# A change to a kernel

A Trainium2 kernel in Tile for eight cores. Each change is traced through the code before it is run; then its result is given, and at the end why.

## The inputs

From the reference program:

~~~python
D_MODEL = 1024
BATCH = 1
SEQ = 1024
DEPTH = 1
RET_HEADS = 4
RET_HD = 64
GDN_HEADS = 4
GDN_HD = 128
HG_HEADS = 4
HG_HD = 64
RET_W = RET_HEADS * RET_HD
GDN_W = GDN_HEADS * GDN_HD
HG_W = HG_HEADS * HG_HD
MIX_W = RET_W + GDN_W + HG_W
CHUNK = 64
CONV_W = 4
ROPE_BASE = 10000.0
N_GROUPS = 4
EXP_PER_GROUP = 8
N_EXPERTS = N_GROUPS * EXP_PER_GROUP
TOP_K = 2
D_EXPERT = 512
MOE_BLOCK = 256
EPS = 1e-6
_SPLITS = (RET_W,) * 4 + (GDN_W,) * 3 + (GDN_HEADS, GDN_HEADS, GDN_W) + (HG_W,) * 4
IN_W = sum(_SPLITS)
_SPLIT_IDX = tuple(int(v) for v in np.cumsum(_SPLITS)[:-1])
kernel_name = 'hybrid_ret_gdn_hgrn2_hmoe'
_drawn_inputs = setup_float32
def setup_float32(seed: int = 0) -> dict:
    key = jax.random.key(0)
    ks = jax.random.split(key, 20)
    f32 = jnp.float32
    def nrm(k, shape, scale):
        return jax.random.normal(k, shape, f32) * scale
    return {
        'x': nrm(ks[0], (BATCH, SEQ, D_MODEL), 1.0),
        'w_in': nrm(ks[1], (DEPTH, D_MODEL, IN_W), D_MODEL ** -0.5),
        'w_out': nrm(ks[2], (DEPTH, MIX_W, D_MODEL), MIX_W ** -0.5),
        'gdn_conv': nrm(ks[3], (DEPTH, CONV_W, 3 * GDN_W), CONV_W ** -0.5),
        'gdn_a_log': jnp.log(jax.random.uniform(ks[4], (DEPTH, GDN_HEADS), f32, 1.0, 16.0)),
        'gdn_dt_bias': nrm(ks[5], (DEPTH, GDN_HEADS), 0.5) - 2.0,
        'ret_norm': 1.0 + nrm(ks[6], (DEPTH, RET_W), 0.02),
        'gdn_norm': 1.0 + nrm(ks[7], (DEPTH, GDN_HD), 0.02),
        'hgrn_norm': 1.0 + nrm(ks[8], (DEPTH, HG_W), 0.02),
        'hgrn_lower_bounds': nrm(ks[9], (DEPTH, HG_W), 0.5),
        'attn_norm': 1.0 + nrm(ks[10], (DEPTH, D_MODEL), 0.02),
        'ffn_norm': 1.0 + nrm(ks[11], (DEPTH, D_MODEL), 0.02),
        'router_group': nrm(ks[12], (DEPTH, D_MODEL, N_GROUPS), D_MODEL ** -0.5),
        'router_expert': nrm(ks[13], (DEPTH, D_MODEL, N_EXPERTS), D_MODEL ** -0.5),
        'w_gate': nrm(ks[14], (DEPTH, N_EXPERTS, D_MODEL, D_EXPERT), D_MODEL ** -0.5),
        'w_up': nrm(ks[15], (DEPTH, N_EXPERTS, D_MODEL, D_EXPERT), D_MODEL ** -0.5),
        'w_down': nrm(ks[16], (DEPTH, N_EXPERTS, D_EXPERT, D_MODEL), D_EXPERT ** -0.5),
        'final_norm': 1.0 + nrm(ks[17], (D_MODEL,), 0.02),
    }
def setup_float32(seed=0):
    import zlib
    import numpy as np
    out = dict(_drawn_inputs(seed))
    spreads = {}
    factors = {'ret_norm': 16.064,
     'gdn_norm': 13.272,
     'hgrn_norm': 18.575,
     'final_norm': 8.275,
     'ffn_norm': 4.179}
    for name, (base, spread) in spreads.items():
        noise = np.random.default_rng([zlib.crc32(name.encode()), seed]).standard_normal(out[name].shape)
        drawn = base * np.exp(spread * noise) if base else spread * noise
        out[name] = jnp.asarray(drawn.astype(out[name].dtype))
    for name, factor in factors.items():
        out[name] = (out[name] * factor).astype(out[name].dtype)
    return out
def setup_inputs():
    return {k: jnp.asarray(v).astype(jnp.bfloat16) for k, v in setup_float32(0).items()}
~~~

## The kernel

This version passes the check below. Parts that the changes do not touch are left out, as marked.

~~~python
import math
import numpy as np
# ... lines 3 to 8 stand in the diff
OP = mybir.AluOpType
AX = mybir.AxisListType
G8 = [list(range(8))]
EPS = 1e-6
NB = 4
CW = 1026
def input_shard_spec():
    ex = (None, ("core_a", "core_b", "hbm"), None, None)
    return {"w_gate": ex, "w_up": ex, "w_down": ex}
def _tables():
    s = np.arange(128)
    t = np.arange(128)
    incl = (s[:, None] <= t[None, :]).astype(np.float32)
    lev = []
    for b in (1, 2, 4, 8, 16, 32, 64):
        m = (s[:, None] // (2 * b) == t[None, :] // (2 * b)) & ((s[:, None] // b) % 2 == 0) & ((t[None, :] // b) % 2 == 1)
        lev.append(m.astype(np.float32))
    perm = np.zeros((128, 64), np.float32)
    for i in range(32):
        perm[i + 32, i] = -1.0
        perm[i, i + 32] = 1.0
    reset = np.tile((np.arange(512) % 32 != 0).astype(np.float32), (128, 1))
    same16 = s[:, None] // 16 == t[None, :] // 16
    m0 = (same16 & (s[:, None] <= t[None, :])).astype(np.int32).view(np.float32)
    m1 = ((s[:, None] // 32 == t[None, :] // 32) & ((s[:, None] // 16) % 2 == 0) & ((t[None, :] // 16) % 2 == 1)).astype(np.int32).view(np.float32)
    bm = (s[:, None] // 32 == np.arange(4)[None, :]).astype(np.float32)
    iota = np.tile(np.arange(128, dtype=np.float32), (128, 1))
    off = {}
    def pack(**parts):
# ... lines 38 to 41 left out
        return np.concatenate(list(parts.values()), 1)
    const = pack(incl=incl, mb=np.where(incl > 0, 0.0, -1e30).astype(np.float32), perm=perm, m0=m0, m1=m1, iota=iota)
    constb = pack(bm=bm, lev=np.concatenate(lev, 1), reset=reset).astype(ml_dtypes.bfloat16)
    heads = []
    for h in range(4):
        lg = math.log(1.0 - 2.0 ** (-5.0 - h))
        d = np.where(incl > 0, np.exp(lg * np.maximum(t[None, :] - s[:, None], 0)), 0.0) * 64 ** -0.5
        zc = np.ones((128, 128))
        zc[:, :64] = (np.exp(lg * (127.0 - s)) * 64 ** -0.5)[:, None]
        xi = np.zeros((128, 512))
        xi[:64] = np.exp(lg * ((np.arange(512) % 128) + 1.0))[None]
        gn = np.tile(np.exp(lg * 128 * np.arange(5))[None], (128, 1))
        heads.append(np.concatenate([d, zc, xi, gn], 1))
# ... lines 55 to 57 left out
    for hf in range(2):
# ... lines 59 to 63 left out
        halves.append(a)
    halves = np.stack(halves).astype(np.float32)
    return const, constb, off, heads, halves
def kernel(tc, ins, outs):
    _body(tc, ins, outs, None)
def _body(tc, ins, outs, probe):
    from contextlib import ExitStack
    nc = tc.nc
    v, a, g, pe, sy = nc.vector, nc.scalar, nc.gpsimd, nc.tensor, nc.sync
# ... lines 73 to 79 left out
    NC_, NH, NV = const_np.shape[1], heads_np.shape[2], halves_np.shape[2]
    pid = sy.partition_id()
# ... lines 82 to 90 left out
    P = st.enter_context(tc.sbuf_pool(name="main", bufs=1))
    D = st.enter_context(tc.tile_pool(name="dram", bufs=1, space=bass.MemoryType.DRAM))
    a_small = st.enter_context(tc.sbuf_pool(name="small", bufs=1))
    def cs(t, k, n=None):
        o, w = off[k]
        return t[:, o:o + (n or w)]
    a.preload_act_table_set("natural_log_exp_and_others")
    x = ins["x"]
    w_in = ins["w_in"]
    wo = P.tile([128, 4, 2, 1024], BF, name="wo")
    A = st.enter_context(tc.sbuf_pool(name="arena", bufs=1))
    M1_ctx = ExitStack()
    M1 = M1_ctx.enter_context(tc.sbuf_pool(name="mix1", bufs=1))
    Mx_ctx = ExitStack()
    M = Mx_ctx.enter_context(tc.sbuf_pool(name="mix", bufs=1))
    TM = Mx_ctx.enter_context(tc.sbuf_pool(name="tmp", bufs=3))
    xs = A.tile([128, 4, 1024], BF, name="xs", offset=32800)
    idb = P.tile([128, 3, 128], BF, name="idb")
    sy.dma_start(out=idb[:], in_=idb_d[:, :].rearrange("p (a b) -> p a b", a=3))
    for tt in range(4):
        e, hh = ((sy, half), (a, halfa))[tt % 2]
        e.dma_start(out=xs[:, tt, :], in_=x[0, bass.ds(hh * 512 + tt * 128, 128), :])
    rowa = a_small.tile([8, 128], BF, name="rowa")
    g.dma_start(out=rowa[:], in_=ins["attn_norm"][0, :].rearrange("(k p) -> k p", p=128))
# ... lines 115 to 118 left out
    g.dma_start(out=flag[:], in_=flag_d[bass.ds(halfg, 1), :].to_broadcast([128, 1]))
    g.dma_start(out=xh[:], in_=x[0, bass.ds(halfg * 508, 4), :])
    hp = P.tile([128, 2], BF, name="hp")
    for i in range(3):
        g.dma_start(out=rows[16 + 4 * i:20 + 4 * i, :], in_=ins["gdn_conv"][0, :, bass.ds(i * 512 + hg * 128, 128)])
    g.dma_start(out=rows[8:16, :], in_=ins["ffn_norm"][0, :].rearrange("(k p) -> k p", p=128))
    g.dma_start(out=rows[28:29, :], in_=ins["gdn_norm"][:, :])
    g.dma_start(out=hp[:, 0:1], in_=ins["gdn_a_log"][:, bass.ds(hg, 1)].to_broadcast([128, 1]))
    g.dma_start(out=hp[:, 1:2], in_=ins["gdn_dt_bias"][:, bass.ds(hg, 1)].to_broadcast([128, 1]))
    rrow = a_small.tile([1, 128], BF, name="rrow")
    g.dma_start(out=rrow[:, 0:64], in_=ins["ret_norm"][:, bass.ds(hg * 64, 64)])
    g.dma_start(out=rrow[:, 64:128], in_=ins["hgrn_norm"][:, bass.ds(hg * 64, 64)])
    W = A.tile([128, 8, CW], BF, name="W", offset=0)
    cols = [(1536, 128, 128), (1024, 128, 0), (512, 64, 896), (3592, 64, 960), (2560, 1, 1024), (2564, 1, 1025), (2048, 128, 256),
            (256, 64, 512), (3336, 64, 576), (0, 64, 384), (3080, 64, 448), (2568, 128, 640), (768, 64, 768), (3848, 64, 832)]
    for c0, w, o in cols:
        sy.dma_start(out=W[:, :, o:o + w], in_=w_in[0, :, bass.ds(c0 + h * w, w)].rearrange("(k p) c -> p k c", p=128))
    K = P.tile([128, NC_], F32, name="K")
    sy.dma_start(out=K[:], in_=const_d[:, :])
    Kb = P.tile([128, constb_np.shape[1]], BF, name="Kb")
    sy.dma_start(out=Kb[:], in_=constb_d[:, :])
    KV = P.tile([128, NV], F32, name="KV")
    sy.dma_start(out=KV[0:64, :], in_=halves_d[bass.ds(half * 64, 64), :])
    KH = P.tile([128, NH], F32, name="KH")
    sy.dma_start(out=KH[:], in_=heads_d[bass.ds(h * 128, 128), :])
# ... lines 144 to 150 stand in the diff
    def late_loads():
        sy.dma_start(out=xo[0:64, :], in_=x[0, bass.ds(pid * 64, 64), :])
        sy.dma_start(out=xo[64:128, :], in_=x[0, bass.ds(pid * 64 + 512, 64), :])
        sy.dma_start(out=wr[:, :, 0:4], in_=ins["router_group"][0, :, :].rearrange("(k p) c -> p k c", p=128))
        sy.dma_start(out=wr[:, :, 4:36], in_=ins["router_expert"][0, :, :].rearrange("(k p) c -> p k c", p=128))
# ... lines 156 to 163 stand in the diff
            load_expert(e)
    w3 = {}
    def load_expert(e):
        for t, n, k in zip(w3[e], ("w_gate", "w_up", "w_down"), (8, 8, 4)):
            src = ins[n][0, e].rearrange("(k p) f -> p k f", p=128)
            for i in range(4):
                sl = slice(i * k // 4, (i + 1) * k // 4)
                sy.dma_start(out=t[:, sl], in_=src[:, sl])
    ident = P.tile([128, 128], F32, name="identf")
    v.tensor_copy(ident[:], idb[:, 0, :])
    ident = ident[:]
    incl = cs(K, "incl")
    eps = P.tile([128, 4], F32, name="eps")
    v.memset(eps[:, 0:1], EPS)
    v.memset(eps[:, 1:2], math.log(128 ** -0.5))
    v.memset(eps[:, 2:3], 1.0)
    v.memset(eps[:, 3:4], 0.0)
    eps_c, lnq_c, one_c, zero_c = (eps[:, i:i + 1] for i in range(4))
    onesf = P.tile([128, 128], F32, name="onesf")
    v.memset(onesf[:], 1.0)
    onesr = P.tile([128, 128], F32R, name="onesr")
    v.tensor_copy(onesr[:], onesf[:])
    bones = P.tile([128, 128], F32, name="bones")
    v.memset(bones[:], 0.0)
    v.memset(bones[0:64, 0:64], 1.0)
# ... lines 189 to 192 left out
    PS = PSctx.enter_context(tc.psum_pool(name="ps", bufs=3))
    PO = PSctx.enter_context(tc.psum_pool(name="po", bufs=1))
    def ps(shape=(128, 512), dt=F32, tag="g"):
        return PS.tile(list(shape), dt, name="ps" + tag, tag=tag)
    def ph_(shape=(128, 512), dt=F32):
        return ps(shape, dt, "h")
    def big(name, w=512, dt=F32):
        return M.tile([128, w], dt, name=name)
    def tmp(dt=F32, w=512, tag="t", p=128):
        return TM.tile([p, w], dt, name=tag, tag=tag, bufs={"t": 4, "cv": 3, "s2": 1, "u": 4}.get(tag, 2))
    def show(name, ap):
        if probe is not None:
            probe(nc, name, ap)
    sq = a_small.tile([128, 8], F32, name="sq")
    hi = A.tile([128, 8, 512], BF, name="xhi", offset=16416)
    lo = A.tile([128, 8, 512], BF, name="xlo", offset=24608)
    pr = ps((128, 32), BF)
    pe.transpose(pr[:, 0:8], rowa[:], idb[0:8, 0, 0:8])
    gc = P.tile([128, 32], F32, name="gc")
    v.tensor_copy(gc[:, 0:8], pr[:, 0:8])
    junk = A.tile([128, 1024], BF, name="junk", offset=40992)
    junkd = A.tile([128, 1024], BF, name="junkd", offset=43040)
    for tt in range(4):
        if tt % 2:
            a.activation(junk[:], xs[:, tt, :], ACT.Square, accum_out=sq[:, tt:tt + 1])
        else:
            v.scalar_tensor_tensor(junkd[:], xs[:, tt, :], 1.0, xs[:, tt, :], op0=OP.mult, op1=OP.mult, accum_out=sq[:, tt:tt + 1])
    for k in range(8):
        pt = ps((128, 512), BF, "gh"[k % 2])
        for tt in range(4):
            pe.transpose(pt[:, tt * 128:(tt + 1) * 128], xs[:, tt, k * 128:(k + 1) * 128], idb[:, 0, :])
        a.activation(hi[:, k, :], pt[:], ACT.Copy, scale=gc[:, k:k + 1])
        v.scalar_tensor_tensor(lo[:, k, :], pt[:], gc[:, k:k + 1], hi[:, k, :], op0=OP.mult, op1=OP.subtract)
    prr = ps((128, 32), BF)
    pe.transpose(prr[:, 0:29], rows[:], idb[0:29, 0, 0:29])
    pe.transpose(prr[:, 30:31], rrow[:], idb[0:1, 0, 0:1])
    v.tensor_copy(gc[:, 8:29], prr[:, 8:29])
    v.tensor_copy(gc[:, 30:31], prr[:, 30:31])
    rs = a_small.tile([128, 4], F32, name="rs")
    a.activation(rs[:], sq[:, 0:4], ACT.Ln, scale=1.0 / 1024, bias=eps_c)
    a.activation(rs[:], rs[:], ACT.Exp, scale=-0.5)
    xhf = M1.tile([4, 1024], F32, name="xhf", tag="craw")
    sqh = a_small.tile([4, 2], F32, name="sqh")
    a.activation(junk[0:4, :], xh[:], ACT.Square, accum_out=sqh[:, 0:1])
    a.activation(sqh[:, 1:2], sqh[:, 0:1], ACT.Ln, scale=1.0 / 1024, bias=eps_c[0:4])
    a.activation(sqh[:, 1:2], sqh[:, 1:2], ACT.Exp, scale=-0.5)
    v.tensor_scalar(xhf[:], xh[:], sqh[:, 1:2], flag[0:4, :], op0=OP.mult, op1=OP.mult)
    R = M1.tile([128, 512], F32, name="R")
    dg = tmp()
    pr2 = ps()
    v.tensor_tensor(dg[:].rearrange("p (a b) -> p a b", a=4), ident.unsqueeze(1).to_broadcast([128, 4, 128]), rs[:].unsqueeze(2).to_broadcast([128, 4, 128]), op=OP.mult)
    pe.matmul(pr2[:], onesf[:], dg[:], start=True, stop=True)
    v.tensor_copy(R[:], pr2[:])
    ph = ps((128, 32))
    for k in range(8):
        pe.transpose(ph[:, k * 4:k * 4 + 4], xhf[:, k * 128:(k + 1) * 128], ident[0:4, 0:4])
# ... lines 249 to 251 left out
    gb = gc[:, 0:8].unsqueeze(2).to_broadcast([128, 8, 4])
    v.tensor_tensor(hft[:], ph[:].rearrange("p (a b) -> p a b", b=4), gb, op=OP.mult)
    v.tensor_copy(hhi[:], hft[:])
    v.tensor_tensor(hlo[:], hft[:], hhi[:], op=OP.subtract)
    raw = M1.tile([128, 3, 516], F32, name="raw")
    def fproj(o, tag):
        p = PO.tile([128, 512], F32, name="pj" + tag, tag=tag) if tag[0] == "o" else ps(tag=tag)
# ... lines 259 to 264 left out
    def conv_in(i):
        p = fproj(i * 128, "g")
        v.tensor_tensor(raw[:, i, 3:515], p[:], R[:], op=OP.mult)
        p = ph_((128, 4))
# ... lines 269 to 274 left out
    for tt in range(4):
        p = ph_((128, 130))
# ... lines 277 to 279 left out
        a.activation(vab[:, tt, :], p[:], ACT.Copy, scale=rs[:, tt:tt + 1])
    conv_in(2)
    def silu(dst, src, gain=None, tag="t"):
        e = tmp(tag=tag)
        v.tensor_scalar(e[:], src, -80.0, None, op0=OP.max)
        a.activation(e[:], e[:], ACT.Exp, scale=-1.0)
        a.activation(e[:], e[:], ACT.Ln, bias=one_c)
        a.activation(e[:], e[:], ACT.Exp, scale=-1.0)
        if gain is None:
            v.tensor_tensor(dst, src, e[:], op=OP.mult)
        else:
            v.scalar_tensor_tensor(dst, src, gain, e[:], op0=OP.mult, op1=OP.mult)
    cq = {}
    def conv(i):
        c = tmp(tag="cv")
        a.activation(c[:], raw[:, i, 0:512], ACT.Copy, scale=gc[:, 16 + 4 * i:17 + 4 * i])
        for j in range(1, 4):
            if i < 2:
                v.scalar_tensor_tensor(c[:], raw[:, i, j:j + 512], gc[:, 16 + 4 * i + j:17 + 4 * i + j], c[:], op0=OP.mult, op1=OP.add)
            else:
                w_ = tmp()
                a.activation(w_[:], raw[:, i, j:j + 512], ACT.Copy, scale=gc[:, 16 + 4 * i + j:17 + 4 * i + j])
                g.tensor_tensor(c[:], c[:], w_[:], op=OP.add)
# ... lines 303 to 305 left out
    def l2norm(i, dst):
        s2 = tmp(F32R, tag="s2")
        a.activation(s2[:], cq[i][:], ACT.Square)
        p = ps()
        pe.matmul(p[:], onesr[:], s2[:], start=True, stop=True)
        rr = tmp()
        a.activation(rr[:], p[:], ACT.Ln, bias=eps_c)
        if i == 0:
            a.activation(rr[:], rr[:], ACT.Exp, scale=-0.5, bias=lnq_c)
        else:
            a.activation(rr[:], rr[:], ACT.Exp, scale=-0.5)
        v.tensor_tensor(kq[:, dst, :], cq[i][:], rr[:], op=OP.mult)
# ... lines 318 to 323 left out
    v.tensor_scalar(sp[:, 0, :], vab[:, :, 128], hp[:, 1:2], None, op0=OP.add)
    v.tensor_scalar(sp[:, 1, :], vab[:, :, 129], -1.0, None, op0=OP.mult)
    v.scalar_tensor_tensor(spa, spz, -1.0, spz, op0=OP.mult, op1=OP.max)
    a.activation(spl, spa, ACT.Exp, scale=-1.0)
    a.activation(spl, spl, ACT.Ln, bias=one_c)
    v.scalar_tensor_tensor(spa, spz, 0.0, spl, op0=OP.max, op1=OP.add)
    nea = a_small.tile([128, 1], F32, name="nea")
    a.activation(nea[:], hp[:, 0:1], ACT.Exp)
# ... lines 332 to 334 left out
    a.activation(beta, sp[:, 3, :], ACT.Exp, scale=-1.0)
    pg = ps((128, 8))
    pe.matmul(pg[:, 0:4], incl, gg, start=True, stop=True)
    pe.matmul(pg[:, 4:8], onesf[:], gg, start=True, stop=True)
# ... lines 339 to 341 left out
    v.tensor_tensor(ekd[:], Gc[:, 4:8], Gc[:, 0:4], op=OP.subtract)
    a.activation(ekd[:], ekd[:], ACT.Exp)
    eGl = a_small.tile([128, 8], F32, name="eGl")
    a.activation(eGl[:], Gc[:], ACT.Exp)
# ... lines 346 to 348 left out
    pG, pB = ps(), ps()
    Df = big("GamT")
    idr4 = ident.unsqueeze(1).to_broadcast([128, 4, 128])
    g.tensor_tensor(dgG[:].rearrange("p (a b) -> p a b", a=4), idr4, Gc[:, 0:4].unsqueeze(2).to_broadcast([128, 4, 128]), op=OP.mult)
    g.tensor_tensor(dgB[:].rearrange("p (a b) -> p a b", a=4), idr4, beta.unsqueeze(2).to_broadcast([128, 4, 128]), op=OP.mult)
    pe.matmul(pG[:], onesf[:], dgG[:], start=True, stop=True)
    pe.matmul(pB[:], onesf[:], dgB[:], start=True, stop=True)
    for tt in range(4):
        sl = slice(tt * 128, tt * 128 + 128)
        v.scalar_tensor_tensor(Df[:, sl], pG[:, sl], Gc[:, tt:tt + 1], cs(K, "mb"), op0=OP.subtract, op1=OP.min)
    eGrow = big("eGrow")
    a.activation(eGrow[:], pG[:], ACT.Exp)
    a.activation(Df[:], Df[:], ACT.Exp)
# ... lines 362 to 405 left out
    for hh in range(2):
# ... lines 407 to 416 left out
    for li in range(1, 7):
        for hh in range(2):
# ... lines 419 to 426 left out
            X = th(f"X{hh}")
# ... lines 428 to 454 left out
    for tp in range(2):
# ... lines 456 to 464 left out
        v.tensor_tensor(QtT[:, sl2].rearrange("p (u t) -> p u t", u=2), qd[:, sl2].rearrange("p (u t) -> p u t", u=2),
                        p[:].rearrange("p (u c t) -> p u c t", u=2, c=2)[:, :, 1, :], op=OP.subtract)
    SP = [None]
    fin = M.tile([128, 192], F32, name="fin")
    for n in range(4):
        sl = slice(n * 128, n * 128 + 128)
        last = n == 3
        p = ps((128, 256))
        if n == 0:
            pe.matmul(p[:, 0:128], kdq[:, n, 0, :], uw[:, n, 0, :], start=True, stop=True)
            pe.matmul(p[:, 128:256], PT[:, sl], ident, start=True, stop=True)
# ... lines 476 to 482 left out
        else:
            s_ = M.tile([128, 256], F32, name=f"SP{n}")
            v.tensor_copy(s_[:], p[:])
            SP.append(s_)
    for i in range(2):
        p = fproj(384 + 128 * i, "h")
        v.tensor_tensor(craw[:, i, :], p[:], R[:], op=OP.mult)
    qe = big("qe")
    rot = M1.tile([64, 2, 512], F32, name="rot", tag="zraw")
    sy.dma_start(out=rot[0:32], in_=craw[32:64])
# ... lines 493 to 495 left out
    for i in range(2):
        g.tensor_tensor(qk[0:64, i, :], craw[0:64, i, :], KV[0:64, 0:512], op=OP.mult)
        g.tensor_tensor(t1[0:64, :], rot[:, i, :], KV[0:64, 512:1024], op=OP.mult)
        g.tensor_tensor(qk[0:64, i, :], qk[0:64, i, :], t1[0:64, :], op=OP.add)
    B = slice(64, 128)
# ... lines 501 to 503 left out
    a.activation(t2[B, :], t2[B, :], ACT.Exp, scale=-1.0)
    a.activation(t2[B, :], t2[B, :], ACT.Ln, bias=one_c[B])
    v.scalar_tensor_tensor(t4[B, :], hfv, 0.0, t2[B, :], op0=OP.min, op1=OP.subtract)
    v.tensor_scalar(t4[B, :], t4[B, :], -10.0, None, op0=OP.max)
    v.tensor_tensor_scan(t3[B, :], cs(Kb, "reset")[B, :], t4[B, :], 0.0, op0=OP.mult, op1=OP.add)
    v.scalar_tensor_tensor(t2[B, :], hfv, 0.0, t2[B, :], op0=OP.max, op1=OP.add)
    kg = qk[B, 1, :]
    a.activation(kg, t2[B, :], ACT.Exp, scale=-1.0)
    e = tmp(tag="u")
    v.tensor_scalar(e[B, :], craw[B, 0, :], -80.0, None, op0=OP.max)
    a.activation(e[B, :], e[B, :], ACT.Exp, scale=-1.0)
    a.activation(e[B, :], e[B, :], ACT.Ln, bias=one_c[B])
    a.activation(e[B, :], e[B, :], ACT.Exp, scale=-1.0)
    qg = qk[B, 0, :]
    v.tensor_tensor(qg, craw[B, 0, :], e[B, :], op=OP.mult)
    show("qkr", qk[:].rearrange("p a b -> p (a b)"))
    show("gcum", t3[B, :])
    E = tmp(tag="u")
    g.tensor_copy(E[0:64, :], KH[0:64, 256:768])
    a.activation(E[B, :], t3[B, :], ACT.Exp)
# ... lines 524 to 527 left out
    g.tensor_tensor(d0[B, :].rearrange("p (n c) -> p n c", c=16), g16, g16[:, :, 7:8].to_broadcast([64, 32, 16]), op=OP.subtract)
    g.tensor_tensor(d1[B, :].rearrange("p (n c) -> p n c", c=32), g32, g32[:, :, 15:16].to_broadcast([64, 16, 32]), op=OP.subtract)
    att = big("att")
    g.memset(att[:], 0.0)
    for lv in range(2):
        qab = M.tile([128, 2, 512], F32, name="qab")
        if lv == 0:
            a.activation(qab[B, 0, :], d0[B, :], ACT.Exp)
            a.activation(qab[B, 1, :], d0[B, :], ACT.Exp, scale=-1.0)
        else:
            v.tensor_scalar(qab[B, 0, :], d1[B, :], 0.0, None, op0=OP.min)
            v.tensor_scalar(qab[B, 1, :], d1[B, :], -1.0, 0.0, op0=OP.mult, op1=OP.min)
            a.activation(qab[B, :, :], qab[B, :, :], ACT.Exp)
        (v if lv else g).tensor_tensor(qab[B], qab[B], qk[B], op=OP.mult)
        p = ph_()
        for tt in range(4):
            sl = slice(tt * 128, tt * 128 + 128)
            pe.matmul(p[:, sl], qab[B, 1, sl], qab[B, 0, sl], start=True, stop=True)
        v.copy_predicated(r4(att[:]), m4(cs(K, ("m0", "m1")[lv])).bitcast(I32), r4(p[:]))
# ... lines 547 to 549 left out
    g.tensor_tensor(d2[B, :].rearrange("p (n c) -> p n c", c=32), g32, g32[:, :, 31:32].to_broadcast([64, 16, 32]), op=OP.subtract)
    a.activation(d2[B, :], d2[B, :], ACT.Exp, scale=-1.0)
# ... lines 552 to 555 left out
    a.activation(egl[B, :], gl[B, :], ACT.Exp)
    cumg = a_small.tile([128, 17], F32, name="cumg")
    v.memset(cumg[B, 0:1], 0.0)
    v.tensor_tensor_scan(cumg[B, 1:17], onesf[B, 0:16], gl[B, :], 0.0, op0=OP.mult, op1=OP.add)
    Fm = a_small.tile([128, 16], F32, name="Fm")
    a.activation(Fm[B, :], cumg[B, 0:16], ACT.Exp)
    v.tensor_copy(Fm[0:64, :].rearrange("p (a b) -> p a b", b=4), KH[0:64, 768:772].unsqueeze(2).to_broadcast([64, 4, 4]))
    qx = big("qx")
    g.tensor_tensor(qx[:].rearrange("p (n c) -> p n c", c=32), qe[:].rearrange("p (n c) -> p n c", c=32), Fm[:].unsqueeze(2).to_broadcast([128, 16, 32]), op=OP.mult)
    pkt = ph_()
    for tt in range(4):
        sl = slice(tt * 128, tt * 128 + 128)
        pe.transpose(pkt[:, sl], kst[:, sl], ident)
# ... lines 569 to 571 left out
    for tt in range(4):
        g.tensor_copy(bv[:, tt, 0:64], vab[:, tt, 0:64])
        g.tensor_tensor(bv[:, tt, 64:320].rearrange("p (a b) -> p a b", a=4), vab[:, tt, 64:128].unsqueeze(1).to_broadcast([128, 4, 64]), cs(Kb, "bm").unsqueeze(2).to_broadcast([128, 4, 64]), op=OP.mult)
    pc = ph_()
    for tt in range(4):
        sl = slice(tt * 128, tt * 128 + 128)
# ... lines 578 to 580 left out
    S = M.tile([128, 16, 64], F32, name="S")
    v.memset(S[B, 0, :], 0.0)
    v.memset(S[0:64, 0, :], 0.0)
    for tt in range(4):
        p = ph_((128, 320))
        pe.matmul(p[:], kt[:, tt * 128:(tt + 1) * 128], bv[:, tt, :], start=True, stop=True)
        dst = S[0:64, tt + 1, :] if tt < 3 else fin[0:64, 128:192]
        v.scalar_tensor_tensor(dst, S[0:64, tt, :], KH[0:64, 769:770], p[0:64, 0:64], op0=OP.mult, op1=OP.add)
        for u in range(4):
            n = tt * 4 + u
            dst = S[B, n + 1, :] if n < 15 else fin[B, 128:192]
            v.scalar_tensor_tensor(dst, S[B, n, :], egl[B, n:n + 1], p[B, 64 + u * 64:128 + u * 64], op0=OP.mult, op1=OP.add)
    show("fin", fin[:])
    rec = M1.tile([128, 8, 192], F32, name="rec", tag="raw")
    with tc.collective(replica_groups=G8, shared_outs=[rec[:]], sems=1) as cc:
        (r_,) = cc.sems
        inc = cc.remote_dma_broadcast_einops(rec[:], fin[:], remote_sem=r_, repeat="R p f -> S p R f")
        cc.wait_inc(r_, inc, acquire=[rec[:]])
    zraw = M1.tile([128, 2, 512], F32, name="zraw", tag="zraw")
    for i in range(2):
        p = fproj(640 + 128 * i, ("oT", "oR")[i])
        v.tensor_tensor(zraw[:, i, :], p[:], R[:], op=OP.mult)
    late_loads()
    gz, gr = zraw[:, 0, :], zraw[:, 1, :]
    silu(gz, gz, gc[:, 28:29], tag="u")
    silu(gr, gr, gc[:, 30:31], tag="u")
    oT = PO.tile([128, 512], F32, name="oT", tag="oT")
    pe.matmul(oT[:], zt[:, 0:128], zt[:, 0:512], start=True, stop=False)
    pW = ps()
    Wx = M.tile([128, 512], F32, name="Wx", tag="eGrow")
    for n in range(4):
        sl = slice(n * 128, n * 128 + 128)
# ... lines 613 to 616 left out
    a.activation(Wx[:, 0:128], QtT[:, 0:128], ACT.Copy)
    a.activation(Wx[:, 128:512], pW[:, 128:512], ACT.Copy)
    oR = PO.tile([128, 512], F32, name="oR", tag="oR")
    pe.matmul(oR[:], zt[:, 0:128], zt[:, 0:512], start=True, stop=False)
    for tt in range(4):
        sl = slice(tt * 128, tt * 128 + 128)
        pe.matmul(oR[0:64, sl], vab[:, tt, 0:64], sc[:, sl], start=False, stop=False)
        pe.matmul(oR[0:64, sl], S[0:64, tt, :], qe[0:64, sl], start=False, stop=False)
        pe.matmul(oR[B, sl], vab[:, tt, 64:128], att[:, sl], start=False, stop=False)
        for u in range(4):
            n = tt * 4 + u
            cl = slice(n * 32, n * 32 + 32)
            pe.matmul(oR[B, cl], S[B, n, :], qe[B, cl], start=False, stop=False)
    vp = v.partition_id()
    Sin = M.tile([128, 192], F32, name="Sin")
    v.tensor_scalar(Sin[:], rec[:, bass.ds(vp & 3, 1), :].rearrange("p a b -> p (a b)"), flag[:], None, op0=OP.mult)
# ... lines 633 to 639 left out
    for i, (o, gate, on, hd) in enumerate(((oT, gz, onesr, 128), (oR, gr, bonesr, 64))):
        s2 = tmp(F32R, tag="s2")
        a.activation(s2[:], o[:], ACT.Square)
        p = ps()
        pe.matmul(p[:], on[:], s2[:], start=True, stop=True)
        rr = tmp()
        a.activation(rr[:], p[:], ACT.Ln, scale=1.0 / hd, bias=eps_c)
        a.activation(rr[:], rr[:], ACT.Exp, scale=-0.5)
        m = tmp()
        v.tensor_tensor(m[:], o[:], gate, op=OP.mult)
        v.tensor_tensor(m[:], m[:], rr[:], op=OP.mult)
        show("mixed%d" % i, m[:])
        mv = m[:].rearrange("p (s t) -> p s t", s=8)
        a.activation(snd[:, :, i, 0, :], mv, ACT.Copy)
        v.tensor_tensor(snd[:, :, i, 1, :], mv, snd[:, :, i, 0, :], op=OP.subtract)
    A2 = a_small
    rcv = A2.tile([128, 8, 2, 2, 64], BF, name="rcv")
    with tc.collective(replica_groups=G8, shared_outs=[rcv[:]], sems=1) as cc:
        (r_,) = cc.sems
        inc = cc.remote_dma_broadcast_einops(rcv[:].rearrange("p r a b t -> p r (a b t)"), snd[:].rearrange("p r a b t -> p r (a b t)"), remote_sem=r_, rearrange="R p S f -> S p R f")
        cc.wait_inc(r_, inc, acquire=[rcv[:]])
    Mx_ctx.close()
    M1_ctx.close()
    N_ctx = ExitStack()
    N = N_ctx.enter_context(tc.sbuf_pool(name="moe", bufs=1, reuse_waits="tile"))
# ... lines 665 to 848 stand in the diff
    P2ctx.close()
    N_ctx.close()
    st.close()
~~~

## The check

Each version is built for the chip and then run in the instruction-level simulator with its race detector on. The run must end, and the outputs must be finite and agree with the reference within bounds. A version can fail by a data race, a semaphore race, a deadlock, NaN or inf, wrong values, a read of memory that it has not written, or a refusal by the build. The simulator fills memory that was never written with NaN and refuses most reads of bytes that still belong to an earlier tile. Tile gives a tile its slot at its first write; tiles of one tag take their slots in the order in which the code first writes them, while other ready work may be reordered; a deadlock over slots is found when the kernel is built.

## Change 1, to the kernel above

~~~diff
--- before.py
+++ after.py
@@ -3,6 +3,8 @@
 import ml_dtypes
 import concourse.bass as bass
 from concourse import mybir
+from concourse.libnrt import PhysicalAddress, get_dma_mask_from_physical, logical_to_physical_core_id
+from concourse.kernels.custom_comms.operand import DstId, remote_transfer
 DT = mybir.dt
 F32, F32R, BF, I32 = DT.float32, DT.float32r, DT.bfloat16, DT.int32
 ACT = mybir.ActivationFunctionType
@@ -144,7 +146,7 @@
     wr = P.tile([128, 8, 36], BF, name="wr")
     xo = P.tile([128, 1024], BF, name="xo")
     wod = ins["w_out"]
-    Y = D.tile([1024 + 512, 1024], BF, name="Y")
+    Ys = [D.tile([1024 + 512, 512], BF, name=f"Y{i}") for i in range(2)]
     hall = D.tile([8, 128, 1024], BF, name="hall")
     zt = P.tile([128, 1024], BF, name="zt")
     g.memset(zt[:], 0.0)
@@ -156,8 +158,9 @@
         sy.dma_start(out=wo[:, :, 0, :], in_=wod[0, 256:768, :].rearrange("(h p) n -> p h n", p=128))
         sy.dma_start(out=wo[0:64, :, 1, :], in_=wod[0, 0:256, :].rearrange("(h p) n -> p h n", p=64))
         sy.dma_start(out=wo[64:128, :, 1, :], in_=wod[0, 768:1024, :].rearrange("(h p) n -> p h n", p=64))
-        for j in range(12):
-            sy.dma_start(out=Y[j * 128:(j + 1) * 128, :], in_=zt[:])
+        for y_ in Ys:
+            for j in range(6):
+                sy.dma_start(out=y_[j * 256:(j + 1) * 256, :].rearrange("(b p) f -> p b f", p=128), in_=zt[:].rearrange("p (b f) -> p b f", b=2))
         for e in range(2):
             w3[e] = (A.tile([128, 8, 512], BF, name=f"wg{e}", offset=e * 24576), A.tile([128, 8, 512], BF, name=f"wu{e}", offset=e * 24576 + 8192),
                      A.tile([128, 4, 1024], BF, name=f"wd{e}", offset=e * 24576 + 16384))
@@ -665,184 +668,221 @@
     N2 = N_ctx.enter_context(tc.sbuf_pool(name="moe2", bufs=2, reuse_waits="tile"))
     for e in (2, 3):
         w3[e] = (N.tile([128, 8, 512], BF, name=f"wg{e}"), N.tile([128, 8, 512], BF, name=f"wu{e}"), N.tile([128, 4, 1024], BF, name=f"wd{e}"))
-        load_expert(e)
+    ffb = N.tile([128, 1024], BF, name="ffb")
+    sy.dma_start(out=ffb[:], in_=ins["ffn_norm"][:, :].to_broadcast([128, 1024]))
+    load_expert(2)
+    load_expert(3)
     fnb = N.tile([128, 1024], BF, name="fnb")
     sy.dma_start(out=fnb[:], in_=ins["final_norm"][:].unsqueeze(0).to_broadcast([128, 1024]))
+    gwr = N.tile([128, 8, 36], F32, name="gwr")
+    v.tensor_tensor(gwr[:], wr[:], gc[:, 8:16].unsqueeze(2).to_broadcast([128, 8, 36]), op=OP.mult)
+    h1 = N.tile([128, 1024], F32, name="h1")
+    hr = N.tile([128, 1024], BF, name="hr")
+    h1T = N.tile([128, 8, 128], F32, name="h1T")
+    sm = N.tile([128, 64], F32, name="sm")
+    junk3 = N.tile([128, 1024], BF, name="junk3")
+    Wd = N.tile([128, 40], F32, name="Wd")
+    Wall = N.tile([128, 8, 40], F32, name="Wall")
     mx = N.tile([128, 4, 2, 2, 128], BF, name="mx")
     for hf_ in range(2):
-        (v.tensor_copy if hf_ else g.tensor_copy)(mx[:, :, :, :, hf_ * 64:hf_ * 64 + 64].rearrange("p h a b t -> p (h a b) t"),
-                                                  rcv[:, hf_ * 4:hf_ * 4 + 4].rearrange("p h a b t -> p (h a b) t"))
-    h1 = N.tile([128, 1024], F32, name="h1")
-    for nh in range(2):
-        p = ps()
-        ns = slice(nh * 512, nh * 512 + 512)
-        for c in range(16):
-            hh, i, q = c // 4, (c // 2) % 2, c % 2
-            pe.matmul(p[:], mx[:, hh, i, q, :], wo[:, hh, i, ns], start=c == 0, stop=c == 15)
-        v.tensor_tensor(h1[:, ns], p[:], xo[:, ns], op=OP.add)
-    show("h1", h1[:])
-    junk3 = N.tile([128, 1024], BF, name="junk3")
-    sm = N.tile([128, 64], F32, name="sm")
-    a.activation(junk3[:], h1[:], ACT.Square, accum_out=sm[:, 0:1])
-    rs2 = sm[:, 1:2]
-    a.activation(rs2, sm[:, 0:1], ACT.Ln, scale=1.0 / 1024, bias=eps_c)
-    a.activation(rs2, rs2, ACT.Exp, scale=-0.5)
-    hn = N.tile([128, 1024], BF, name="hn")
-    a.activation(hn[:], h1[:], ACT.Copy, scale=rs2)
-    gwr = N.tile([128, 8, 36], F32, name="gwr")
-    v.tensor_tensor(gwr[:], wr[:], gc[:, 8:16].unsqueeze(2).to_broadcast([128, 8, 36]), op=OP.mult)
-    h1T = N.tile([128, 8, 128], F32, name="h1T")
-    for kk in range(2):
-        p = ps()
-        for k in range(4):
-            pe.transpose(p[:, k * 128:(k + 1) * 128], h1[:, (kk * 4 + k) * 128:(kk * 4 + k + 1) * 128], ident)
-        v.tensor_copy(h1T[:, kk * 4:kk * 4 + 4, :].rearrange("p a b -> p (a b)"), p[:])
-    pl = ps((128, 36))
-    for k in range(8):
-        pe.matmul(pl[:], h1T[:, k, :], gwr[:, k, :], start=k == 0, stop=k == 7)
-    lg = N.tile([128, 36], F32, name="lg")
-    v.tensor_scalar(lg[:], pl[:], rs2, None, op0=OP.mult)
-    show("lg", lg[:])
-    ngm = sm[:, 2:3]
-    v.tensor_reduce(ngm, lg[:, 0:4], axis=AX.X, op=OP.max)
-    goh = sm[:, 4:8]
-    v.tensor_scalar(goh, lg[:, 0:4], ngm, None, op0=OP.is_equal)
-    gsc = sm[:, 40:44]
-    v.tensor_tensor_scan(gsc, onesf[:, 0:4], goh, 0.0, op0=OP.mult, op1=OP.add)
-    v.tensor_scalar(gsc, gsc, 1.0, None, op0=OP.is_equal)
-    v.tensor_tensor(goh, goh, gsc, op=OP.mult)
-    ge = sm[:, 8:12]
-    v.tensor_scalar(ge, lg[:, 0:4], ngm, None, op0=OP.subtract)
-    gs = sm[:, 12:13]
-    a.activation(ge, ge, ACT.Exp, accum_out=gs)
-    pgt = sm[:, 13:14]
-    v.reciprocal(pgt, gs)
-    msk = N.tile([128, 32], F32, name="msk")
-    v.tensor_scalar(sm[:, 36:40], goh, 1e30, -1e30, op0=OP.mult, op1=OP.add)
-    v.tensor_tensor(msk[:].rearrange("p (a b) -> p a b", b=8), lg[:, 4:36].rearrange("p (a b) -> p a b", b=8), goh.unsqueeze(2).to_broadcast([128, 4, 8]), op=OP.mult)
-    v.tensor_tensor(msk[:].rearrange("p (a b) -> p a b", b=8), msk[:].rearrange("p (a b) -> p a b", b=8), sm[:, 36:40].unsqueeze(2).to_broadcast([128, 4, 8]), op=OP.add)
-    m8 = sm[:, 16:24]
-    v.max(m8, msk[:])
-    d21 = sm[:, 24:25]
-    v.tensor_tensor(d21, sm[:, 17:18], sm[:, 16:17], op=OP.subtract)
-    a.activation(d21, d21, ACT.Exp)
-    v.tensor_scalar(sm[:, 25:26], d21, 1.0, None, op0=OP.add)
-    v.reciprocal(sm[:, 26:27], sm[:, 25:26])
-    p12 = sm[:, 28:30]
-    v.tensor_tensor(p12[:, 0:1], sm[:, 26:27], pgt, op=OP.mult)
-    v.tensor_tensor(p12[:, 1:2], p12[:, 0:1], d21, op=OP.mult)
-    Wt = N.tile([128, 2, 32], F32, name="Wt")
-    for i in range(2):
-        v.tensor_scalar(Wt[:, i, :], msk[:], sm[:, 16 + i:17 + i], p12[:, i:i + 1], op0=OP.is_equal, op1=OP.mult)
-    Wd = N.tile([128, 32], F32, name="Wd")
-    v.tensor_tensor(Wd[:], Wt[:, 0, :], Wt[:, 1, :], op=OP.add)
-    show("Wd", Wd[:])
-    Wall = N.tile([128, 8, 32], F32, name="Wall")
-    with tc.collective(replica_groups=G8, shared_outs=[Wall[:], hall[:]], sems=1) as cc:
-        (r_,) = cc.sems
-        inc = cc.remote_dma_broadcast_einops(hall[:], hn[:], remote_sem=r_, repeat="R p f -> S R p f")
-        inc += cc.remote_dma_broadcast_einops(Wall[:], Wd[:], remote_sem=r_, repeat="R p f -> S p R f")
-        cc.wait_inc(r_, inc, acquire=[Wall[:], hall[:]])
+        (v.tensor_copy if hf_ else a.copy)(mx[:, :, :, :, hf_ * 64:hf_ * 64 + 64].rearrange("p h a b t -> p (h a b) t"),
+                                           rcv[:, hf_ * 4:hf_ * 4 + 4].rearrange("p h a b t -> p (h a b) t"))
+    with tc.collective(replica_groups=G8, shared_outs=[Wall[:], hall[:]], sems=3) as cc:
+        sems = list(cc.sems)
+        incs = []
+        for nh in range(2):
+            p = ps()
+            ns = slice(nh * 512, nh * 512 + 512)
+            for c in range(16):
+                hh, i, q = c // 4, (c // 2) % 2, c % 2
+                pe.matmul(p[:], mx[:, hh, i, q, :], wo[:, hh, i, ns], start=c == 0, stop=c == 15)
+            v.tensor_tensor(h1[:, ns], p[:], xo[:, ns], op=OP.add)
+            v.tensor_tensor(hr[:, ns], h1[:, ns], ffb[:, ns], op=OP.mult)
+            incs.append(cc.remote_dma_broadcast_einops(hall[:, :, ns], hr[:, ns], remote_sem=sems[nh], repeat="R p f -> S R p f"))
+            a.activation(junk3[:, ns], h1[:, ns], ACT.Square, accum_out=sm[:, nh:nh + 1])
+            p = ph_()
+            for k in range(4):
+                pe.transpose(p[:, k * 128:(k + 1) * 128], h1[:, (nh * 4 + k) * 128:(nh * 4 + k + 1) * 128], ident)
+            a.activation(h1T[:, nh * 4:nh * 4 + 4, :].rearrange("p a b -> p (a b)"), p[:], ACT.Copy)
+        show("h1", h1[:])
+        pl = ps((128, 36))
+        for k in range(8):
+            pe.matmul(pl[:], h1T[:, k, :], gwr[:, k, :], start=k == 0, stop=k == 7)
+        v.tensor_tensor(sm[:, 2:3], sm[:, 0:1], sm[:, 1:2], op=OP.add)
+        rs2 = Wd[:, 32:33]
+        a.activation(sm[:, 2:3], sm[:, 2:3], ACT.Ln, scale=1.0 / 1024, bias=eps_c)
+        a.activation(rs2, sm[:, 2:3], ACT.Exp, scale=-0.5)
+        lg = N.tile([128, 36], F32, name="lg")
+        v.tensor_scalar(lg[:], pl[:], rs2, None, op0=OP.mult)
+        show("lg", lg[:])
+        gmx = sm[:, 3:4]
+        v.tensor_reduce(gmx, lg[:, 0:4], axis=AX.X, op=OP.max)
+        goh = sm[:, 4:8]
+        v.tensor_scalar(goh, lg[:, 0:4], gmx, None, op0=OP.is_equal)
+        gsc = sm[:, 40:44]
+        v.tensor_tensor_scan(gsc, onesf[:, 0:4], goh, 0.0, op0=OP.mult, op1=OP.add)
+        v.scalar_tensor_tensor(goh, gsc, 1.0, goh, op0=OP.is_equal, op1=OP.mult)
+        ge = sm[:, 8:12]
+        v.tensor_scalar(ge, lg[:, 0:4], gmx, None, op0=OP.subtract)
+        gs = sm[:, 12:13]
+        a.activation(ge, ge, ACT.Exp, accum_out=gs)
+        msk = N.tile([128, 32], F32, name="msk")
+        m48 = msk[:].rearrange("p (a b) -> p a b", b=8)
+        v.tensor_scalar(sm[:, 36:40], goh, 1e30, -1e30, op0=OP.mult, op1=OP.add)
+        v.tensor_tensor(m48, lg[:, 4:36].rearrange("p (a b) -> p a b", b=8), goh.unsqueeze(2).to_broadcast([128, 4, 8]), op=OP.mult)
+        v.tensor_tensor(m48, m48, sm[:, 36:40].unsqueeze(2).to_broadcast([128, 4, 8]), op=OP.add)
+        m8 = sm[:, 16:24]
+        v.max(m8, msk[:])
+        d21 = sm[:, 24:25]
+        v.tensor_tensor(d21, sm[:, 17:18], sm[:, 16:17], op=OP.subtract)
+        lastexp = a.activation(d21, d21, ACT.Exp)
+        v.scalar_tensor_tensor(sm[:, 25:26], d21, 1.0, gs, op0=OP.add, op1=OP.mult)
+        p12 = sm[:, 28:30]
+        v.reciprocal(p12[:, 0:1], sm[:, 25:26])
+        v.tensor_tensor(p12[:, 1:2], p12[:, 0:1], d21, op=OP.mult)
+        Wt = N.tile([128, 2, 32], F32, name="Wt")
+        for i in range(2):
+            v.tensor_scalar(Wt[:, i, :], msk[:], sm[:, 16 + i:17 + i], p12[:, i:i + 1], op0=OP.is_equal, op1=OP.mult)
+        v.tensor_tensor(Wd[:, 0:32], Wt[:, 0, :], Wt[:, 1, :], op=OP.add)
+        show("Wd", Wd[:])
+        incs.append(cc.remote_dma_broadcast_einops(Wall[:], Wd[:], remote_sem=sems[2], repeat="R p f -> S p R f"))
+        for nh in range(2):
+            cc.wait_inc(sems[nh], incs[nh], acquire=[hall[:, :, nh * 512:nh * 512 + 512]])
+        cc.wait_inc(sems[2], incs[2], acquire=[Wall[:]])
     PSctx.close()
+    def act_set_after(name, inst):
+        pl_ = a.preload_act_table_set(name)
+        tc.add_manual_dep(pl_.ins, inst.ins.name, mybir.DependencyInfo(mybir.DependencyClass.NoSync, mybir.DependencyReason.DATA), reason="table set order")
+    act_set_after("silu_and_others", lastexp)
     P2ctx = ExitStack()
     Q = P2ctx.enter_context(tc.psum_pool(name="q", bufs=8))
     def q8(shape, dt=F32):
         return Q.tile(list(shape), dt, name="q", tag="q")
+    def fl(ap):
+        return ap.rearrange("p a b -> p (a b)")
     W4 = N.tile([128, 8, 4], F32, name="W4")
     v.tensor_copy(W4[:], Wall[:, :, bass.ds(vp * 4, 4)])
     mk = N.tile([128, 8, 4], BF, name="mk")
     v.tensor_scalar(mk[:], W4[:], 0.0, None, op0=OP.is_gt)
-    cm = N.tile([128, 8, 4], BF, name="cm")
-    v.memset(cm[:, 0, :], 0.0)
-    for j in range(1, 8):
-        v.tensor_tensor(cm[:, j, :], cm[:, j - 1, :], mk[:, j - 1, :], op=OP.add)
-    pp = q8((128, 32))
-    pe.matmul(pp[:], idb[:, 1, :], cm[:].rearrange("p a b -> p (a b)"), start=True, stop=False)
-    pe.matmul(pp[:], idb[:, 2, :], mk[:].rearrange("p a b -> p (a b)"), start=False, stop=True)
+    pp = q8((128, 8, 4))
+    pe.matmul(fl(pp[:]), idb[:, 2, :], fl(mk[:]), start=True, stop=False)
+    for i in range(7):
+        pe.matmul(pp[:, i + 1:8, :], idb[:, 1, :], mk[:, i:i + 1, :].to_broadcast([128, 7 - i, 4]), start=False, stop=i == 6)
     pos = N.tile([128, 8, 4], F32, name="pos")
     pen = N.tile([128, 8, 4], F32, name="pen")
     v.tensor_scalar(pen[:], mk[:], -1e6, 1e6, op0=OP.mult, op1=OP.add)
-    v.tensor_tensor(pos[:].rearrange("p a b -> p (a b)"), pp[:], pen[:].rearrange("p a b -> p (a b)"), op=OP.add)
-    info = N.tile([128, 8, 4, 5], BF, name="info")
-    g.iota(info[:, :, :, 0], [[1, 8], [0, 4]], base=0, channel_multiplier=0, allow_small_or_imprecise_dtypes=True)
+    v.tensor_tensor(pos[:], pp[:], pen[:], op=OP.add)
+    posb = N.tile([128, 8, 4], BF, name="posb")
+    v.tensor_copy(posb[:], pos[:])
+    info = N.tile([128, 8, 4, 7], BF, name="info")
+    g.iota(info[:, :, :, 0], [[128, 8], [0, 4]], base=0, channel_multiplier=0, allow_small_or_imprecise_dtypes=True)
     g.iota(info[:, :, :, 1], [[0, 8], [0, 4]], base=0, channel_multiplier=1, allow_small_or_imprecise_dtypes=True)
-    v.tensor_copy(info[:, :, :, 2], W4[:])
-    v.tensor_tensor(info[:, :, :, 3], W4[:], info[:, :, :, 2], op=OP.subtract)
-    g.memset(info[:, :, :, 4], 1.0)
+    g.memset(info[:, :, :, 6], 1.0)
+    rsw = Wall[:, :, 32:33].to_broadcast([128, 8, 4])
+    g.tensor_copy(info[:, :, :, 2], W4[:])
+    g.tensor_tensor(info[:, :, :, 3], W4[:], info[:, :, :, 2], op=OP.subtract)
+    g.tensor_copy(info[:, :, :, 4], rsw)
+    g.tensor_tensor(info[:, :, :, 5], rsw, info[:, :, :, 4], op=OP.subtract)
     trash = N.tile([128, 4], F32, name="trash")
     g.iota(trash[:], [[128, 4]], base=1024, channel_multiplier=1, allow_small_or_imprecise_dtypes=True)
-    iota = cs(K, "iota")
-    disp = []
-    for e in range(4):
-        pi = q8((128, 5))
+    iob = N.tile([128, 128], BF, name="iob")
+    g.iota(iob[:], [[1, 128]], base=0, channel_multiplier=0, allow_small_or_imprecise_dtypes=True)
+    hrows = hall[:].rearrange("r p f -> (r p) f")
+    def dispatch(e):
+        oh = N2.tile([128, 8, 128], BF, name="oh", tag="oh")
+        v.tensor_tensor(oh[:], iob[:].unsqueeze(1).to_broadcast([128, 8, 128]), posb[:, :, e:e + 1].to_broadcast([128, 8, 128]), op=OP.is_equal)
+        pi = q8((128, 7))
         for j in range(8):
-            oh = N2.tile([128, 128], BF, name="oh", tag="oh", bufs=8)
-            v.tensor_scalar(oh[:], iota, pos[:, j, e:e + 1], None, op0=OP.is_equal)
-            pe.matmul(pi[:], oh[:], info[:, j, e, :], start=j == 0, stop=j == 7)
-        ix = N2.tile([128, 8], F32, name="ix", tag="ix", bufs=4)
+            pe.matmul(pi[:], oh[:, j, :], info[:, j, e, :], start=j == 0, stop=j == 7)
+        ix = N2.tile([128, 12], F32, name="ix", tag="ix", bufs=4)
         ii = N2.tile([128, 2], I32, name="ii", tag="ii", bufs=4)
-        v.tensor_copy(ix[:, 0:5], pi[:])
-        v.scalar_tensor_tensor(ix[:, 5:6], ix[:, 0:1], 128.0, ix[:, 1:2], op0=OP.mult, op1=OP.add)
-        v.tensor_copy(ii[:, 0:1], ix[:, 5:6])
-        v.tensor_tensor(ix[:, 6:7], ix[:, 2:3], ix[:, 3:4], op=OP.add)
-        v.tensor_scalar(ix[:, 4:5], ix[:, 4:5], -1.0, 1.0, op0=OP.mult, op1=OP.add)
-        v.scalar_tensor_tensor(ix[:, 5:6], ix[:, 4:5], trash[:, e:e + 1], ix[:, 5:6], op0=OP.mult, op1=OP.add)
-        v.tensor_copy(ii[:, 1:2], ix[:, 5:6])
+        v.tensor_copy(ix[:, 0:7], pi[:])
+        v.tensor_tensor(ii[:, 0:1], ix[:, 0:1], ix[:, 1:2], op=OP.add)
         xe = N2.tile([128, 1024], BF, name="xe", tag="xe", bufs=4)
-        g.indirect_dma_start(out=xe[:], out_offset=None, in_=hall[:].rearrange("r p f -> (r p) f"),
-                             in_offset=bass.IndirectOffsetOnAxis(ap=ii[:, 0:1], axis=0))
-        disp.append((ix, ii, xe))
-    for e in range(4):
-        ix, ii, xe = disp[e]
-        wge, wue, wde = (t[:] for t in w3[e])
-        xT = N2.tile([128, 8, 128], BF, name="xT", tag="xT")
+        g.indirect_dma_start(out=xe[:], out_offset=None, in_=hrows, in_offset=bass.IndirectOffsetOnAxis(ap=ii[:, 0:1], axis=0))
+        v.tensor_tensor(ix[:, 7:9], ix[:, 2:6:2], ix[:, 3:6:2], op=OP.add)
+        v.tensor_scalar(ix[:, 9:10], ix[:, 6:7], -1.0, 1.0, op0=OP.mult, op1=OP.add)
+        v.tensor_tensor(ix[:, 10:11], ix[:, 0:1], ix[:, 1:2], op=OP.add)
+        v.scalar_tensor_tensor(ii[:, 1:2], ix[:, 9:10], trash[:, e:e + 1], ix[:, 10:11], op0=OP.mult, op1=OP.add)
+        return ix, ii, xe
+    def gathered(d):
+        ix, ii, xe = d
+        xs_ = N2.tile([128, 1024], BF, name="xs_", tag="xs_")
+        a.activation(xs_[:, 0:512], xe[:, 0:512], ACT.Copy, scale=ix[:, 8:9])
+        v.tensor_scalar(xs_[:, 512:1024], xe[:, 512:1024], ix[:, 8:9], None, op0=OP.mult)
+        xT = N2.tile([128, 8, 128], BF, name="xT", tag="xT", bufs=4)
         pt = q8((128, 8, 128), BF)
         for k in range(8):
-            pe.transpose(pt[:, k, :], xe[:, k * 128:(k + 1) * 128], idb[:, 0, :])
-        v.tensor_tensor(xT[:], pt[:], gc[:, 8:16].unsqueeze(2).to_broadcast([128, 8, 128]), op=OP.mult)
+            pe.transpose(pt[:, k, :], xs_[:, k * 128:(k + 1) * 128], idb[:, 0, :])
+        a.activation(xT[:, 0:4], pt[:, 0:4], ACT.Copy)
+        v.tensor_copy(xT[:, 4:8], pt[:, 4:8])
+        return xT
+    def gate_up(e, xT):
+        wge, wue, wde = w3[e]
         pgt_, pup = q8((128, 4, 128)), q8((128, 4, 128))
-        for f in range(4):
-            for k in range(8):
-                pe.matmul(pgt_[:, f, :], wge[:, k, f * 128:(f + 1) * 128], xT[:, k, :], start=k == 0, stop=k == 7)
-            for k in range(8):
-                pe.matmul(pup[:, f, :], wue[:, k, f * 128:(f + 1) * 128], xT[:, k, :], start=k == 0, stop=k == 7)
+        for w_, p in ((wge, pgt_), (wue, pup)):
+            for f in range(4):
+                for k in range(8):
+                    pe.matmul(p[:, f, :], w_[:, k, f * 128:(f + 1) * 128], xT[:, k, :], start=k == 0, stop=k == 7)
         sg = N2.tile([128, 4, 128], BF, name="sg", tag="sg")
         hT = N2.tile([128, 4, 128], BF, name="hT", tag="hT")
-        a.activation(sg[:], pgt_[:], ACT.Silu)
+        i_ = a.activation(sg[:], pgt_[:], ACT.Silu)
         v.tensor_tensor(hT[:], sg[:], pup[:], op=OP.mult)
-        ye = N2.tile([128, 1024], BF, name="ye", tag="ye")
+        return hT, i_
+    def down(e, hT, d):
+        ix, ii, xe = d
+        ye = N2.tile([128, 2, 512], BF, name="ye", tag="ye")
         for nh in range(2):
             pd = q8((128, 512))
             for f in range(4):
-                pe.matmul(pd[:], hT[:, f, :], wde[:, f, nh * 512:(nh + 1) * 512], start=f == 0, stop=f == 3)
+                pe.matmul(pd[:], hT[:, f, :], w3[e][2][:, f, nh * 512:(nh + 1) * 512], start=f == 0, stop=f == 3)
             if nh:
-                a.activation(ye[:, 512:1024], pd[:], ACT.Copy, scale=ix[:, 6:7])
+                a.activation(ye[:, nh, :], pd[:], ACT.Copy, scale=ix[:, 7:8])
             else:
-                v.tensor_scalar(ye[:, 0:512], pd[:], ix[:, 6:7], None, op0=OP.mult)
-        g.indirect_dma_start(out=Y[:], out_offset=bass.IndirectOffsetOnAxis(ap=ii[:, 1:2], axis=0), in_=ye[:], in_offset=None, compute_op=OP.add)
-    ry = N.tile([128, 8, 1024], BF, name="ry", tag="ry")
-    with tc.collective(replica_groups=G8, shared_outs=[ry[:]], sems=1) as cc:
-        (r_,) = cc.sems
-        inc = cc.remote_dma_broadcast_einops(ry[:], Y[0:1024, :].rearrange("(s p) f -> s p f", p=128), remote_sem=r_, rearrange="R S p f -> S p R f")
-        cc.wait_inc(r_, inc, acquire=[ry[:]])
-    for nh in range(2):
-        p = q8((128, 512))
-        ns = slice(nh * 512, nh * 512 + 512)
-        for r in range(8):
-            pe.matmul(p[:], idb[:, 0, :], ry[:, r, ns], start=r == 0, stop=r == 7)
-        v.tensor_tensor(h1[:, ns], h1[:, ns], p[:], op=OP.add)
+                v.tensor_scalar(ye[:, nh, :], pd[:], ix[:, 7:8], None, op0=OP.mult)
+            g.indirect_dma_start(out=Ys[nh][:], out_offset=bass.IndirectOffsetOnAxis(ap=ii[:, 1:2], axis=0), in_=ye[:, nh, :], in_offset=None, compute_op=OP.add)
+    ds_ = [dispatch(e) for e in range(4)]
+    xts = [gathered(d) for d in ds_]
+    hts = {}
+    for e in range(5):
+        if e < 4:
+            hts[e], silu_i = gate_up(e, xts[e])
+        if e:
+            down(e - 1, hts[e - 1], ds_[e - 1])
+    act_set_after("natural_log_exp_and_others", silu_i)
+    ry = A.tile([128, 8, 1024], BF, name="ry", offset=24576)
+    fo = A.tile([128, 8, 1024], BF, name="fo", offset=0)
+    rys = [ry[:, 0:4, :].rearrange("p a (b c) -> p (a b) c", c=512), ry[:, 4:8, :].rearrange("p a (b c) -> p (a b) c", c=512)]
+    with tc.collective(replica_groups=G8, shared_outs=[ry[:]], sems=2) as cc:
+        sems = list(cc.sems)
+        incs = [cc.remote_dma_broadcast_einops(rys[nh], Ys[nh][0:1024, :].rearrange("(s p) f -> s p f", p=128), remote_sem=sems[nh], rearrange="R S p f -> S p R f") for nh in range(2)]
+        for nh in range(2):
+            cc.wait_inc(sems[nh], incs[nh], acquire=[rys[nh]])
+        for nh in range(2):
+            p = q8((128, 512))
+            ns = slice(nh * 512, nh * 512 + 512)
+            for r in range(8):
+                pe.matmul(p[:], idb[:, 0, :], rys[nh][:, r, :], start=r == 0, stop=r == 7)
+            v.tensor_tensor(h1[:, ns], h1[:, ns], p[:], op=OP.add)
+            a.activation(junk3[:, ns], h1[:, ns], ACT.Square, accum_out=sm[:, 30 + nh:31 + nh])
     show("h2", h1[:])
-    a.activation(junk3[:], h1[:], ACT.Square, accum_out=sm[:, 30:31])
-    rs3 = sm[:, 31:32]
-    a.activation(rs3, sm[:, 30:31], ACT.Ln, scale=1.0 / 1024, bias=eps_c)
+    rs3 = sm[:, 32:33]
+    v.tensor_tensor(rs3, sm[:, 30:31], sm[:, 31:32], op=OP.add)
+    a.activation(rs3, rs3, ACT.Ln, scale=1.0 / 1024, bias=eps_c)
     a.activation(rs3, rs3, ACT.Exp, scale=-0.5)
     ob = N.tile([128, 1024], BF, name="ob")
     v.scalar_tensor_tensor(ob[:], h1[:], rs3, fnb[:], op0=OP.mult, op1=OP.mult)
-    fo = N.tile([128, 8, 1024], BF, name="fo", tag="ry")
     with tc.collective(replica_groups=G8, shared_outs=[fo[:]], sems=1) as cc:
         (r_,) = cc.sems
-        inc = cc.remote_dma_broadcast_einops(fo[:], ob[:], remote_sem=r_, repeat="R p f -> S p R f")
-        cc.wait_inc(r_, inc, acquire=[fo[:]])
+        for arm in tc.SwitchCoreId([mybir.EngineType.Pool], n=512):
+            rank = arm.logical % 8
+            ph0 = logical_to_physical_core_id(arm.logical - rank, arm.node_id_4, trn_type="TRN2")
+            free = get_dma_mask_from_physical(arm.pa.phys, ph0)
+            mask = sum(1 << q for q in [q for q in range(16) if free >> q & 1][:8])
+            pa = PhysicalAddress.from_phys(ph0)
+            cc.remote_dma_fused([remote_transfer(dst_ids=[DstId(rid=pa.rid, pnc=pa.pnc)], dma_engine_mask=mask, remote_sem=r_.sem, src=ob[:], dst=fo[:, rank, :])])
+            if rank == 0:
+                cc.wait_inc(r_, 64, acquire=[fo[:]])
     out = outs[0]
     for hf_ in range(2):
         (sy, a)[hf_].dma_start(out=out[0, hf_ * 512:(hf_ + 1) * 512, :].rearrange("(r p) f -> p r f", p=64), in_=fo[hf_ * 64:hf_ * 64 + 64])
~~~

### Trace

1. Hunks in order.
 - Imports add `PhysicalAddress`, `remote_transfer` and others.
 - DRAM `Y` [1536,1024] becomes `Ys`, two tiles of [1536,512], each zeroed by six DMAs.
 - `ffb` is added, with new load order; `gwr`, `h1`, `hr`, `Wd`[128,40] and `Wall`[128,8,40] are declared early.
 - The h1/router block moves inside a collective with three semaphores; `hall` is sent in two halves.
 - Table preloads get manual order.
 - Dispatch is rewritten: `pp` as [128,8,4], `posb`, `iob`, seven-column `info`, `ix` of 12.
 - Expert work is pipelined over `q` (8 slots).
 - `ry` and `fo` move to arena offsets 24576 and 0.
 - The last broadcast becomes a fused send to rank 0.

2. Zeroing of Ys. `y_[j * 256:(j + 1) * 256, :].rearrange("(b p) f -> p b f", p=128)` is [128,2,512], and `zt` viewed as `p (b f)` is the same shape. j=0 covers rows 0-255, j=3 covers 768-1023, j=5 covers 1280-1535. All 1536 rows are zeroed.

3. PSUM in the first collective. Tag g and tag h have three banks each and PO has two, so eight in all. Each nh takes one g and one h; `pl` takes a third g. Every slot has a reader that ends its use (`v.tensor_tensor(h1...)`, the Copy into `h1T`, the lg scaling). No slot cycle.

4. Halves of hall. For nh=0 the send writes `hall[:, :, 0:512]` from `hr[:, 0:512]`, written one line above from `ffb`, whose DMA is issued earlier. For nh=1 it is columns 512-1023 with another semaphore. Each semaphore is waited by its own `cc.wait_inc(sems[nh], incs[nh], ...)`, so no wait can be filled by another stream. The gather reads both halves through `hrows`, so it needs both acquires.

5. Wd. Which of its 40 columns are written? `rs2 = Wd[:, 32:33]` gets the Exp. `v.tensor_tensor(Wd[:, 0:32], ...)` fills 0-31. `lg` and `Wt` only read column 32 or other tiles. No memset of `Wd` is printed in the new block, and the tile is created there. The send is `cc.remote_dma_broadcast_einops(Wall[:], Wd[:], ...)`, whose source is all 40 columns. Columns 33-39, 28 bytes on each of 128 partitions, are read by the DMA without any write under this name. The `moe` pool opens after `Mx_ctx.close()` and `M1_ctx.close()`, so those bytes are either old mixer bytes or NaN fill. The readers of `Wall` take `bass.ds(vp * 4, 4)`, at most columns 28-31, and 32:33, so no later arithmetic sees the junk. The read itself still stands: the check counts a read of unwritten bytes or an earlier tile's bytes as a failure, and nothing closes this.

6. Router arithmetic. p1 = 1/((1+d21)*gs), formed by `scalar_tensor_tensor` and `reciprocal`, equals the old product of two reciprocals. `goh` is masked by `gsc == 1` in one instruction. Both agree with the old values.

7. Positions. `pp` starts with idb[2] over all 32 columns. i=0 adds ones·mk[0] to blocks 1-7, i=3 adds mk[3] to 4-7, i=6 adds mk[6] to 7. Block j thus gets the sum of mk[0..j-1], the same as the old `cm`. Only the first matmul has start, so its written bits hold, and the PSUM page of the Trainium skill says a matmul without that flag accumulates where the bit is set. The matmul with `stop` writes only block 7, but that page states the last flag changes nothing on the chip. `posb` in bf16 is exact up to 256 and the penalty is far from 0-127, so the comparison with `iob` holds.

8. Dispatch indices. Column 0 holds 128*j, at most 896, exact in bf16; column 1 holds 0-127. Their sum is the row. Columns 2-5 are hi/lo of weight and rs; `ix[:, 2:6:2]` is columns 2 and 4, `ix[:, 3:6:2]` is 3 and 5, so 7 is weight and 8 is rs. All seven `info` columns are written. An empty slot has ix9=1 and goes to 1024+128e+p, at most 1535, inside `Ys`. Rows within one scatter are unique, as the DMA page requires.

9. Slots of q. First writes run pp, pi0-pi3, pt0-pt3, then pgt/pup of expert 0, pgt/pup of 1, pd twice for 0, and so on to pd of 3. pt3 takes the slot of pp, whose reader `v.tensor_tensor(pos...)` is long before. Later trips wait only on earlier readers. No cycle. The ScalarE and VectorE reads of one `pt` bank are kept apart by bank dependencies.

10. Arena. `ry` covers bytes 24576-40959, which are wg1 and wu1; `fo` covers 0-16383, wg0 and wu0. Their readers are the gate_up matmuls for e=1 and e=0; both tiles are listed in `shared_outs`, so readiness follows their release. `rys[0]` views ry[:,0:4] as [128,8,512], contiguous; sizes match.

11. Final send. Each rank selects eight engines; eight ranks times eight increments is 64, matching `wait_inc(r_, 64, ...)` on rank 0. On ranks 1-7 no core sends to local `fo`, and no wait runs there. Yet after the switch every core executes `in_=fo[hf_ * 64:hf_ * 64 + 64]`. On those cores the 16384 bytes at offset 0 still hold expert 0 weights. The read is of an earlier tile's data. Whether those cores' outputs are compared is not shown, but the read occurs on each of the seven.

12. Weighing. Two reads of bytes never written under their tile remain open: `Wd[:, 33:40]` in the broadcast on every core, and `fo` on seven cores. The first is met earlier and on every schedule. Values consumed on rank 0 look right, so a checker that lets both reads through a DMA could let the version pass. The forecast is a refused read at the `Wd` broadcast.

Verdict before the run: it reads memory that it has not written, or goes out of bounds (chance of passing: 42 in 100).

### Result

The version read memory that it had not written, or went out of bounds.

~~~text
concourse.bass_interp.WorkerFailure: Worker process crashed during simulation: 2 (exit code 1), 4 (exit code 1), 5 (exit code 1), 7 (exit code 1)
Worker 2 raised RuntimeError: Attempt to read data for sbuf tensor Wd_1269 (id: 194) accessed memory that's potentially conflicting with
- bv_982 (line 574, id: 156)
(The other workers' errors are in this exception's `raised`, and on stderr.)
~~~

## Why change 1 failed

Another version passed the same check. Against the failing version (the hunks that bear on the fault; one other is left out):

~~~diff
--- before.py
+++ after.py
@@ -682,6 +682,7 @@
     sm = N.tile([128, 64], F32, name="sm")
     junk3 = N.tile([128, 1024], BF, name="junk3")
     Wd = N.tile([128, 40], F32, name="Wd")
+    v.memset(Wd[:], 0.0)
     Wall = N.tile([128, 8, 40], F32, name="Wall")
     mx = N.tile([128, 4, 2, 2, 128], BF, name="mx")
     for hf_ in range(2):
~~~

`Wd = N.tile([128, 40], F32, name="Wd")` is wider than what is written into it. `rs2 = Wd[:, 32:33]` takes one column and `v.tensor_tensor(Wd[:, 0:32], Wt[:, 0, :], Wt[:, 1, :], op=OP.add)` takes 32, so 33 of 40 columns get a write. The send `cc.remote_dma_broadcast_einops(Wall[:], Wd[:], ...)` reads all 40.

Columns 33 to 39, 28 bytes per partition, lie where the closed mixer pool kept `bv`, whose bytes were never overwritten under the name `Wd`. The message names exactly that pair: a read of `Wd_1269` meeting `bv_982`. The deciding rule, that such a read is refused, comes from the check's statement and the message.

`v.memset(Wd[:], 0.0)` ahead of the collective writes every column before the send, which cures the cause. The passing kernel before the change had `Wd` and `Wall` 32 wide, filled whole.

A chip would likely take no harm from this read. The code reads only columns 0 to 31 of `Wall` by `bass.ds(vp * 4, 4)` and column 32 by `rsw`, so the stale padding is carried and then ignored. Here the checker objects.

The trace in hindsight. The forecast was right. Step 5 decided it: the seven unwritten columns and 28 bytes recount correctly, and the result settles its choice between NaN fill and old mixer bytes: `bv`'s bytes on the reported worker.

Step 12 says "Two reads of bytes never written under their tile remain open"; for `fo` on ranks 1 to 7 that fault was not reached in this run. One hunk of the passing version is left out above, so whether it writes `fo` on those ranks cannot be read from the lines printed here.

Step 11 says "no wait runs there" as though a wait ran on rank 0. `cc.wait_inc` executes nothing by default, inside a switch arm too; it makes later accesses of `fo` wait. An access after the join, such as the output DMA, waits for 64 on every rank, and the join pads ranks 1 to 7 up to that count, so such a wait gives no data to `fo` there. Step 10 leaned on `shared_outs` for readiness, with no printed line shown for it.

To carry over. When a tile that is sent whole is widened to carry an extra column, add up the columns written and compare them with the width the send reads, padding included.
